# State-space mixer gated-norm sum of squares: moved from GpSimd accumulation to ScalarE squares plus per-group TensorE column sums in PSUM

A Trainium2 kernel in raw Bass, reviewed for correctness before it was run.

## The reference

~~~python
import math
import jax, jax.numpy as jnp
from jax import lax
import numpy as np
D_MODEL = 1024
BATCH = 1
SEQ = 256
DEPTH = 2
CHUNK = 64
N_MIXERS = 3
ROPE_THETA = 500000.0
EPS = 1e-6
NEG = -1e30
SWA_HEADS = 16
SWA_KV_HEADS = 2
SWA_HEAD_DIM = 64
SWA_WINDOW = 128
SWA_WINDOW_CHUNKS = SWA_WINDOW // CHUNK
SWA_ROT_DIM = SWA_HEAD_DIM // 4
SWA_QKV_DIM = (SWA_HEADS + 2 * SWA_KV_HEADS) * SWA_HEAD_DIM
SSM_D_INNER = 2 * D_MODEL
SSM_HEAD_DIM = 64
SSM_HEADS = SSM_D_INNER // SSM_HEAD_DIM
SSM_GROUPS = 8
SSM_STATE = 128
SSM_CONV = 4
SSM_BLOCK = CHUNK
SSM_CONV_DIM = SSM_D_INNER + 2 * SSM_GROUPS * SSM_STATE
SSM_IN_DIM = SSM_D_INNER + SSM_CONV_DIM + SSM_HEADS
MLA_HEADS = 16
MLA_Q_RANK = 768
MLA_KV_RANK = 256
MLA_NOPE_DIM = 64
MLA_ROPE_DIM = 32
MLA_V_DIM = 64
MLA_Q_BLOCK = 128
MLA_DOWN_DIM = MLA_Q_RANK + MLA_KV_RANK + MLA_ROPE_DIM
D_FF = 3584
N_EXPERTS = 8
TOP_K = 2
kernel_name = 'hybrid_swa_ssd_mla_moe_trunk'
def rmsnorm(x, g):
    xf = x.astype(jnp.float32)
    y = xf * lax.rsqrt(jnp.mean(xf * xf, axis=-1, keepdims=True) + EPS)
    return (y * g.astype(jnp.float32)).astype(x.dtype)
def rope_tables(positions, rot_dim):
    inv_freq = ROPE_THETA ** (-jnp.arange(0, rot_dim, 2, dtype=jnp.float32) / rot_dim)
    ang = positions.astype(jnp.float32)[..., None] * inv_freq
    return jnp.cos(ang), jnp.sin(ang)
def _apply_rope(t, cos, sin):
    tf = t.astype(jnp.float32)
    t1, t2 = jnp.split(tf, 2, axis=-1)
    c = cos[:, :, None, :]
    s = sin[:, :, None, :]
    return jnp.concatenate([t1 * c - t2 * s, t2 * c + t1 * s], axis=-1).astype(t.dtype)
def _partial_rope(t, cos, sin):
    return jnp.concatenate([_apply_rope(t[..., :SWA_ROT_DIM], cos, sin), t[..., SWA_ROT_DIM:]], axis=-1)
def _band_chunks(t, n_back):
    n_chunks = t.shape[1]
    tp = jnp.pad(t, [(0, 0), (n_back, 0)] + [(0, 0)] * (t.ndim - 2))
    return jnp.concatenate([tp[:, j:j + n_chunks] for j in range(n_back + 1)], axis=2)
def swa_sink_attention(h, cos, sin, w_qkv, b_qkv, sinks, w_o):
    bsz, seq, _ = h.shape
    n_chunks = seq // CHUNK
    grp = SWA_HEADS // SWA_KV_HEADS
    n_back = SWA_WINDOW_CHUNKS - 1
    qkv = h @ w_qkv + b_qkv
    q, k, v = jnp.split(qkv, [SWA_HEADS * SWA_HEAD_DIM, (SWA_HEADS + SWA_KV_HEADS) * SWA_HEAD_DIM], axis=-1)
    q = _partial_rope(q.reshape(bsz, seq, SWA_HEADS, SWA_HEAD_DIM), cos, sin)
    k = _partial_rope(k.reshape(bsz, seq, SWA_KV_HEADS, SWA_HEAD_DIM), cos, sin)
    q = q.reshape(bsz, n_chunks, CHUNK, SWA_KV_HEADS, grp, SWA_HEAD_DIM)
    k = _band_chunks(k.reshape(bsz, n_chunks, CHUNK, SWA_KV_HEADS, SWA_HEAD_DIM), n_back)
    v = _band_chunks(v.reshape(bsz, n_chunks, CHUNK, SWA_KV_HEADS, SWA_HEAD_DIM), n_back)
    s = jnp.einsum('bcqkgd,bcskd->bckgqs', q, k, preferred_element_type=jnp.float32) * (SWA_HEAD_DIM ** -0.5)
    key_chunk = jnp.arange(n_chunks)[:, None] - n_back + jnp.arange(n_back + 1)[None, :]
    valid = jnp.repeat(key_chunk >= 0, CHUNK, axis=1)
    s = jnp.where(valid[None, :, None, None, None, :], s, NEG)
    sink = sinks.astype(jnp.float32).reshape(1, 1, SWA_KV_HEADS, grp, 1, 1)
    m = jnp.maximum(jnp.max(s, axis=-1, keepdims=True), sink)
    p = jnp.exp(s - m)
    p = p / (jnp.sum(p, axis=-1, keepdims=True) + jnp.exp(sink - m))
    o = jnp.einsum('bckgqs,bcskd->bcqkgd', p.astype(v.dtype), v)
    return o.reshape(bsz, seq, SWA_HEADS * SWA_HEAD_DIM) @ w_o
def _causal_dwconv(u, w, b):
    y = lax.conv_general_dilated(u, w[:, None, :].astype(u.dtype), window_strides=(1,), padding=[(SSM_CONV - 1, 0)], dimension_numbers=('NWC', 'WIO', 'NWC'), feature_group_count=u.shape[-1])
    return y + b
def _ssd_scan(x, dt, a, bm, cm):
    bsz, seq, grp, rep, hp = x.shape
    n_chunks = seq // SSM_BLOCK
    blk = SSM_BLOCK
    def to_chunks(t):
        return jnp.moveaxis(t.reshape(bsz, n_chunks, blk, *t.shape[2:]), 1, 0)
    causal = jnp.tril(jnp.ones((blk, blk), dtype=bool))
    def step(state, inp):
        xk, dtk, bk, ck = inp
        xf = xk.astype(jnp.float32)
        bf = bk.astype(jnp.float32)
        cf = ck.astype(jnp.float32)
        acum = jnp.cumsum(dtk * a, axis=1)
        seg = acum[:, :, None] - acum[:, None, :]
        decay = jnp.exp(jnp.where(causal[None, :, :, None, None], seg, -jnp.inf))
        cb = jnp.einsum('btgn,bsgn->btsg', cf, bf)
        xdt = xf * dtk[..., None]
        y_diag = jnp.einsum('btsgr,bsgrp->btgrp', cb[..., None] * decay, xdt)
        y_off = jnp.einsum('btgn,bgrpn->btgrp', cf, state) * jnp.exp(acum)[..., None]
        last = acum[:, -1]
        w_s = jnp.exp(last[:, None] - acum)
        new_state = state * jnp.exp(last)[..., None, None] + jnp.einsum('bsgn,bsgr,bsgrp->bgrpn', bf, w_s, xdt)
        return new_state, (y_diag + y_off).astype(xk.dtype)
    state0 = jnp.zeros((bsz, grp, rep, hp, bm.shape[-1]), jnp.float32)
    _, y = lax.scan(step, state0, (to_chunks(x), to_chunks(dt), to_chunks(bm), to_chunks(cm)))
    return jnp.moveaxis(y, 0, 1).reshape(x.shape)
def mamba2_ssd(h, w_in, conv_w, conv_b, dt_bias, a_log, d_skip, norm_g, w_out):
    bsz, seq, _ = h.shape
    rep = SSM_HEADS // SSM_GROUPS
    zxbcdt = h @ w_in
    z, xbc, dt = jnp.split(zxbcdt, [SSM_D_INNER, SSM_D_INNER + SSM_CONV_DIM], axis=-1)
    xbc = jax.nn.silu(_causal_dwconv(xbc, conv_w, conv_b))
    xs, bm, cm = jnp.split(xbc, [SSM_D_INNER, SSM_D_INNER + SSM_GROUPS * SSM_STATE], axis=-1)
    xs = xs.reshape(bsz, seq, SSM_GROUPS, rep, SSM_HEAD_DIM)
    bm = bm.reshape(bsz, seq, SSM_GROUPS, SSM_STATE)
    cm = cm.reshape(bsz, seq, SSM_GROUPS, SSM_STATE)
    dt = jax.nn.softplus(dt.astype(jnp.float32) + dt_bias.astype(jnp.float32)).reshape(bsz, seq, SSM_GROUPS, rep)
    a = -jnp.exp(a_log.astype(jnp.float32)).reshape(SSM_GROUPS, rep)
    y = _ssd_scan(xs, dt, a, bm, cm)
    y = y + xs * d_skip.reshape(SSM_GROUPS, rep)[..., None].astype(xs.dtype)
    y = y.reshape(bsz, seq, SSM_D_INNER)
    y = rmsnorm(y * jax.nn.silu(z), norm_g)
    return y @ w_out
def mla_attention(h, cos, sin, w_down, q_norm, kv_norm, w_uq, w_ukv, w_o):
    bsz, seq, _ = h.shape
    lat = h @ w_down
    c_q, c_kv, k_rope = jnp.split(lat, [MLA_Q_RANK, MLA_Q_RANK + MLA_KV_RANK], axis=-1)
    q = (rmsnorm(c_q, q_norm) @ w_uq).reshape(bsz, seq, MLA_HEADS, MLA_NOPE_DIM + MLA_ROPE_DIM)
    q_nope, q_rope = jnp.split(q, [MLA_NOPE_DIM], axis=-1)
    q_rope = _apply_rope(q_rope, cos, sin)
    kv = (rmsnorm(c_kv, kv_norm) @ w_ukv).reshape(bsz, seq, MLA_HEADS, MLA_NOPE_DIM + MLA_V_DIM)
    k_nope, v = jnp.split(kv, [MLA_NOPE_DIM], axis=-1)
    k_rope = _apply_rope(k_rope[:, :, None, :], cos, sin)[:, :, 0, :]
    scale = (MLA_NOPE_DIM + MLA_ROPE_DIM) ** -0.5
    n_blocks = seq // MLA_Q_BLOCK
    key_chunk = jnp.arange(seq) // CHUNK
    def to_blocks(t):
        return jnp.moveaxis(t.reshape(bsz, n_blocks, MLA_Q_BLOCK, *t.shape[2:]), 1, 0)
    def attend(args):
        qn, qr, idx = args
        q_chunk = (idx * MLA_Q_BLOCK + jnp.arange(MLA_Q_BLOCK)) // CHUNK
        s = (jnp.einsum('bqhd,bkhd->bhqk', qn, k_nope, preferred_element_type=jnp.float32) + jnp.einsum('bqhr,bkr->bhqk', qr, k_rope, preferred_element_type=jnp.float32)) * scale
        s = jnp.where(key_chunk[None, :] <= q_chunk[:, None], s, NEG)
        p = jax.nn.softmax(s, axis=-1)
        return jnp.einsum('bhqk,bkhd->bqhd', p.astype(v.dtype), v)
    o = lax.map(attend, (to_blocks(q_nope), to_blocks(q_rope), jnp.arange(n_blocks)))
    o = jnp.moveaxis(o, 0, 1).reshape(bsz, seq, MLA_HEADS * MLA_V_DIM)
    return o @ w_o
def swiglu(h, w_gu, w_down):
    g, u = jnp.split(h @ w_gu, 2, axis=-1)
    return (jax.nn.silu(g) * u) @ w_down
def moe_swiglu(h, w_router, w_gu, w_down):
    logits = (h @ w_router).astype(jnp.float32)
    top_v, top_i = lax.top_k(logits, TOP_K)
    gates = jax.nn.softmax(top_v, axis=-1)
    combine = jnp.sum(jax.nn.one_hot(top_i, N_EXPERTS, dtype=jnp.float32) * gates[..., None], axis=-2)
    combine = combine.astype(h.dtype)
    out = jnp.zeros_like(h)
    for e in range(N_EXPERTS):
        out = out + combine[..., e:e + 1] * swiglu(h, w_gu[e], w_down[e])
    return out
def setup_inputs(seed: int = 0) -> dict:
    key = jax.random.key(seed)
    ks = iter(jax.random.split(key, 48))
    def nrm(shape, fan_in):
        return jax.random.normal(next(ks), shape, jnp.float32) * (fan_in ** -0.5)
    def gain(shape):
        return 1.0 + 0.02 * jax.random.normal(next(ks), shape, jnp.float32)
    def small(shape, scale):
        return scale * jax.random.normal(next(ks), shape, jnp.float32)
    n_a = len(range(0, DEPTH, N_MIXERS))
    n_b = len(range(1, DEPTH, N_MIXERS))
    n_c = len(range(2, DEPTH, N_MIXERS))
    n_dense = len(range(0, DEPTH, 2))
    n_moe = len(range(1, DEPTH, 2))
    x = jax.random.normal(next(ks), (BATCH, SEQ, D_MODEL), jnp.float32)
    offset = jax.random.randint(next(ks), (BATCH, 1), 0, 1 << 16, dtype=jnp.int32)
    positions = offset + jnp.arange(SEQ, dtype=jnp.int32)[None, :]
    dt0 = jnp.exp(jax.random.uniform(next(ks), (n_b, SSM_HEADS), jnp.float32, minval=math.log(1e-3), maxval=math.log(1e-1)))
    ssm_dt_bias = dt0 + jnp.log(-jnp.expm1(-dt0))
    ssm_a_log = jnp.log(jax.random.uniform(next(ks), (n_b, SSM_HEADS), jnp.float32, minval=1.0, maxval=16.0))
    return {
        'x': x,
        'positions': positions,
        'ln_mix': gain((DEPTH, D_MODEL)),
        'ln_ffn': gain((DEPTH, D_MODEL)),
        'ln_final': gain((D_MODEL,)),
        'swa_w_qkv': nrm((n_a, D_MODEL, SWA_QKV_DIM), D_MODEL),
        'swa_b_qkv': small((n_a, SWA_QKV_DIM), 0.01),
        'swa_sinks': small((n_a, SWA_HEADS), 0.5),
        'swa_w_o': nrm((n_a, SWA_HEADS * SWA_HEAD_DIM, D_MODEL), SWA_HEADS * SWA_HEAD_DIM),
        'ssm_w_in': nrm((n_b, D_MODEL, SSM_IN_DIM), D_MODEL),
        'ssm_conv_w': nrm((n_b, SSM_CONV, SSM_CONV_DIM), SSM_CONV),
        'ssm_conv_b': small((n_b, SSM_CONV_DIM), 0.01),
        'ssm_dt_bias': ssm_dt_bias,
        'ssm_a_log': ssm_a_log,
        'ssm_d': gain((n_b, SSM_HEADS)),
        'ssm_norm': gain((n_b, SSM_D_INNER)),
        'ssm_w_out': nrm((n_b, SSM_D_INNER, D_MODEL), SSM_D_INNER),
        'mla_w_down': nrm((n_c, D_MODEL, MLA_DOWN_DIM), D_MODEL),
        'mla_q_norm': gain((n_c, MLA_Q_RANK)),
        'mla_kv_norm': gain((n_c, MLA_KV_RANK)),
        'mla_w_uq': nrm((n_c, MLA_Q_RANK, MLA_HEADS * (MLA_NOPE_DIM + MLA_ROPE_DIM)), MLA_Q_RANK),
        'mla_w_ukv': nrm((n_c, MLA_KV_RANK, MLA_HEADS * (MLA_NOPE_DIM + MLA_V_DIM)), MLA_KV_RANK),
        'mla_w_o': nrm((n_c, MLA_HEADS * MLA_V_DIM, D_MODEL), MLA_HEADS * MLA_V_DIM),
        'ffn_w_gu': nrm((n_dense, D_MODEL, 2 * D_FF), D_MODEL),
        'ffn_w_down': nrm((n_dense, D_FF, D_MODEL), D_FF),
        'moe_w_router': nrm((n_moe, D_MODEL, N_EXPERTS), D_MODEL),
        'moe_w_gu': nrm((n_moe, N_EXPERTS, D_MODEL, 2 * D_FF), D_MODEL),
        'moe_w_down': nrm((n_moe, N_EXPERTS, D_FF, D_MODEL), D_FF),
    }
def reference(x, positions, ln_mix, ln_ffn, ln_final, swa_w_qkv, swa_b_qkv, swa_sinks, swa_w_o, ssm_w_in, ssm_conv_w, ssm_conv_b, ssm_dt_bias, ssm_a_log, ssm_d, ssm_norm, ssm_w_out, mla_w_down, mla_q_norm, mla_kv_norm, mla_w_uq, mla_w_ukv, mla_w_o, ffn_w_gu, ffn_w_down, moe_w_router, moe_w_gu, moe_w_down):
    cos_a, sin_a = rope_tables(positions, SWA_ROT_DIM)
    cos_c, sin_c = rope_tables(positions, MLA_ROPE_DIM)
    h = x
    for i in range(DEPTH):
        hn = rmsnorm(h, ln_mix[i])
        kind, j = i % N_MIXERS, i // N_MIXERS
        if kind == 0:
            mix = swa_sink_attention(hn, cos_a, sin_a, swa_w_qkv[j], swa_b_qkv[j], swa_sinks[j], swa_w_o[j])
        elif kind == 1:
            mix = mamba2_ssd(hn, ssm_w_in[j], ssm_conv_w[j], ssm_conv_b[j], ssm_dt_bias[j], ssm_a_log[j], ssm_d[j], ssm_norm[j], ssm_w_out[j])
        else:
            mix = mla_attention(hn, cos_c, sin_c, mla_w_down[j], mla_q_norm[j], mla_kv_norm[j], mla_w_uq[j], mla_w_ukv[j], mla_w_o[j])
        h = h + mix
        hn = rmsnorm(h, ln_ffn[i])
        f = i // 2
        if i % 2 == 0:
            h = h + swiglu(hn, ffn_w_gu[f], ffn_w_down[f])
        else:
            h = h + moe_swiglu(hn, moe_w_router[f], moe_w_gu[f], moe_w_down[f])
    return rmsnorm(h, ln_final)
_drawn_inputs = setup_inputs
def setup_inputs(seed=0):
    import zlib
    import numpy as np
    out = dict(_drawn_inputs(seed))
    spreads = {}
    factors = {}
    for name, (base, spread) in spreads.items():
        noise = np.random.default_rng([zlib.crc32(name.encode()), seed]).standard_normal(out[name].shape)
        drawn = base * np.exp(spread * noise) if base else spread * noise
        out[name] = __import__('jax').numpy.asarray(drawn.astype(out[name].dtype))
    for name, factor in factors.items():
        out[name] = (out[name] * factor).astype(out[name].dtype)
    return out
~~~

## The kernel before

This version passed the check below.

Parts that the change does not touch are left out, as marked.

~~~python
import math
from contextlib import ExitStack
import numpy as np
import concourse.bass as bass
from concourse import mybir
ALU = mybir.AluOpType
ACT = mybir.ActivationFunctionType
F32 = mybir.dt.float32
F32R = mybir.dt.float32r
I32 = mybir.dt.int32
BF16 = mybir.dt.bfloat16
AXX = mybir.AxisListType.X
AXXY = mybir.AxisListType.XY
P = 128
T = 256
TT = T // P
D = 1024
KD = D // P
EPS = 1e-6
CH = 64
HEADS, KV, HD = 16, 2, 64
PAIRS = HEADS // 2
QKV = (HEADS + 2 * KV) * HD
ROT = HD // 4
NF = ROT // 2
THETA = 500000.0
FF = 3584
KF = FF // P
NJ = FF // 512
WIDE = [2] * (NJ // 2) + [NJ % 2]
FIRST = [8 * j for j in range(len(WIDE))]
ALIGN = 512
DI = 2 * D
KI = DI // P
G, REP, N = 8, 4, 128
SH = G * REP
CONV = 4
CT = (DI + 2 * G * N) // P
E = 8
RING = 6
SPLIT = 3
AHEAD = 3
HI = 6
LEAD = 4
FAR = 4096.0
SLOT = 2048
LAYER_CHUNKS = 6 * NJ
def build(nc, x, positions, ln_mix, ln_ffn, ln_final, swa_w_qkv, swa_b_qkv, swa_sinks, swa_w_o,
# ... lines 49 to 51 left out
    def sb(name, shape, dt=F32):
        align = ALIGN if math.prod(shape[1:]) >= ALIGN // 4 else 32
        return ctx.enter_context(nc.sbuf_tensor(name, shape, dt, align_bytes=align))
    def sem(name):
        return ctx.enter_context(nc.semaphore(name))
    with ctx:
# ... lines 58 to 86 left out
        def phase(**shapes):
            with ExitStack() as held:
                return [held.enter_context(nc.sbuf_tensor(name, [P, *s[0]], s[1], align_bytes=ALIGN))[:]
                        for name, s in shapes.items()]
        ring = sb("ring", [P, RING, SLOT])
        w_lo = sb("w_lo", [P, SPLIT, SLOT], F32R)
        _, hT, hT_hi, hT_lo = phase(w_hi_dense=((SPLIT, SLOT), F32R), hT=((KD, T), F32), hT_hi=((KD, T), F32R),
                                    hT_lo=((KD, T), F32R))
        _, decay_mov, decay_stat, after, ident_r = phase(
            w_hi_again=((SPLIT, SLOT), F32R), decay_mov=((TT, REP, P), F32R), decay_stat=((2, 3, P), F32R),
            after=((P,), F32R), ident_r=((P,), F32R))
# ... lines 98 to 112 left out
        tri_lt = sb("tri_lt", [P, P])
        ones = sb("ones", [P, P])
        first_slot = sb("first_slot", [P, TT, E])
        jlt = sb("jlt", [P, E, E])
# ... lines 117 to 126 left out
        pos_i = sb("pos_i", [P, TT], I32)
        st = sb("st", [P, 5, 8])
        trig = sb("trig", [P, 4, TT, 2 * NF])
        column = trig[:].rearrange("p a t f -> p (a t f)")
# ... lines 131 to 142 left out
        xg_rows = nc.dram_tensor("xg_rows", (2 * E + 2, P, D), F32).ap()
        y_rows = nc.dram_tensor("y_rows", (2 * E, P, D), F32).ap()
        qkv, kd, qT, kT, vmid, prob, pT, oT_hi, bias_q1, mask_pair = phase(
            qkv=((TT, QKV), F32), kd=((TT, KV, 2, HD), F32), qT=((PAIRS, T), F32), kT=((KV, T), F32),
            vmid=((KV * HD,), F32), prob=((TT, HEADS, P), F32), pT=((HEADS, P), F32),
            oT_hi=((PAIRS, T), F32R), bias_q1=((512,), F32), mask_pair=((2 * CH,), BF16))
        oT_lo, = phase(oT_lo=((PAIRS, T), F32R))
        one_row, hidden_key = mask_pair[0:1, 0:CH], mask_pair[0:1, CH:CH + 1]
        bias_q0 = prob[:].rearrange("p a b c -> p (a b c)")[:, 0:512]
        bias_kv = prob[:].rearrange("p a b c -> p (a b c)")[:, 512:768]
        rtmp = pT[:].rearrange("p a b -> p (a b)")[:, 0:4 * TT * HEADS // 2 * NF]
        vecs = pT[:, 8]
        cwr = pT[:, 9]
        gains0 = pT[:, 10]
        S_BANKS = {(0, 0): (1, 2), (0, 1): (3, 0), (1, 0): (4, 5), (1, 1): (6, 7)}
        O_BANK = {(0, 0): 1, (0, 1): 3, (1, 0): 4, (1, 1): 6}
        f_hT_hi, f_hT_lo = phase(f_hT_hi=((KF, T), F32R), f_hT_lo=((KF, T), F32R))
        f_sg, f_hh = xs[:, 0].rearrange("p (t n) -> p t n", t=TT), xs[:, 1].rearrange("p (t n) -> p t n", t=TT)
        z, _, acc, Xdt, arg, yg_T, sq_acc, XC_last, U = phase(
            z=((G, TT, 256), F32), under_yT_lo=((KI, T), F32), acc=((4, T), F32),
            Xdt=((TT, REP * 64), F32), arg=((3, REP, P), F32), yg_T=((2, T), F32),
            sq_acc=((2, T), F32), XC_last=((4, T), F32), U=((4, T + 3), F32))
        XC = [xs[:, 0].rearrange("p (a b) -> p a b", b=T), xs[:, 1].rearrange("p (a b) -> p a b", b=T), XC_last]
        yT_hi, yT_lo = phase(yT_hi=((KI, T), F32R), yT_lo=((KI, T), F32R))
        skip = rt[:, 10]
        m_sg, m_hh, m_hT_hi, m_hT_lo, xgT_hi, xgT_lo, xg, yg, gain_row, cmp8 = phase(
            m_sg=((2, 512), F32), m_hh=((2, 512), F32), m_hT_hi=((KF, P), F32R), m_hT_lo=((KF, P), F32R),
            xgT_hi=((KD, P), F32R), xgT_lo=((KD, P), F32R), xg=((D,), F32), yg=((D,), F32),
            gain_row=((D,), F32), cmp8=((2, TT, E * E), F32))
        part_masks = sm[:].rearrange("p a b c -> p (a b c)")
        top, bot, not_bot, upper, lower = (part_masks[:, i:i + 1] for i in range(5))
        of_head, of_group = part_masks[:, 8:8 + REP], part_masks[:, 16:16 + G]
        decay_of = zeros[:, 0:3 * P].rearrange("p (b s) -> p b s", b=3)
        bank = [ctx.enter_context(nc.psum_tensor(f"bank{i}", [P, 512], F32)) for i in range(8)]
        FIRST_AT = [(2, 0), (2, 1), (3, 0), (3, 1), (4, 0), (4, 1), (5, 0), (6, 0)]
        first_rows = [bank[b][:, P * a:P * (a + 1)] for b, a in FIRST_AT]
        sel_first, logits_T = m_sg[:, 0, 0:T].rearrange("p (t s) -> p t s", t=TT), m_sg[0:E, 1, 0:T]
        sel_last = cmp8[:].rearrange("p a t j -> p (a t j)").rearrange("p (t s) -> p t s", t=TT)
        sel_last_T = zeros[:, 0:T].rearrange("p (t s) -> p t s", t=TT)
        def of_part(t, q, part):
            return sm[:, t, q].rearrange("p (a x i) -> p x a i", a=2, x=2)[:, part]
        def inv_of(q):
            return st[:, q, 6:8]
        def gu_chunk(c):
            k, n = (2, 1024) if c < 24 else (4, 512)
# ... lines 188 to 209 left out
        c_sums, c_sumsT, c_parts, c_stat, c_abx, c_exp0 = map(
            sem, ("c_sums", "c_sumsT", "c_parts", "c_stat", "c_abx", "c_exp0"))
        c_proj, c_u, c_pad, c_conv, c_xc, c_xT, c_cb, c_abc, c_xd, c_exp, c_m, c_y, c_yadd = map(
            sem, ("c_proj", "c_u", "c_pad", "c_conv", "c_xc", "c_xT", "c_cb", "c_abc", "c_xd",
                  "c_exp", "c_m", "c_y", "c_yadd"))
        c_gated, c_sq, c_norm, c_var, c_sqrt, c_yTsb = map(
            sem, ("c_gated", "c_sq", "c_norm", "c_var", "c_sqrt", "c_yTsb"))
        r_logit, r_max, r_exp, r_sel, r_cnt, r_passes, r_slots = map(
            sem, ("r_logit", "r_max", "r_exp", "r_sel", "r_cnt", "r_passes", "r_slots"))
# ... lines 219 to 267 left out
        def _(pool_e):
# ... lines 269 to 276 left out
            pool_e.memset(tri_lt[:], 1.0)
            pool_e.memset(ones[:], 1.0)
            pool_e.memset(jlt[:], 1.0)
            for i in range(NF):
# ... lines 281 to 292 left out
            pool_e.wait_ge(slot_loaded[1], 16)
            for dst, a in ((bias_kv, 1024), (bias_q0, 0), (bias_q1, 512)):
                pool_e.dma_start(dst, swa_b_qkv[0, a:a + dst.shape[-1]].partition_broadcast(P)).then_inc(bias_loaded, 16)
            for dst, src in ((sinks_in, swa_sinks), (dtb, ssm_dt_bias), (alog, ssm_a_log), (dsk, ssm_d)):
                pool_e.dma_start(dst[:], src[0].partition_broadcast(P)).then_inc(bc_loaded, 16)
            pool_e.dma_start(rw[:], moe_w_router[0].rearrange("(k p) e -> p k e", p=P)).then_inc(bc_loaded, 16)
            pool_e.dma_start(dtw[:], block_of(ssm_w_in[0], 0, KD, C0 + G * N, SH)).then_inc(dtw_loaded, 16)
            pool_e.wait_ge(zeros_ready, 1)
            pool_e.wait_ge(f_gate, 1)
            pool_e.iota(column, [[1, P]], base=-int(FAR), channel_multiplier=0,
                        allow_small_or_imprecise_dtypes=True).then_inc(column_ready, 1)
            for i in range(2 * E + 2):
                for a in range(2):
                    pool_e.dma_start(xg_rows[i][:, 512 * a:512 * (a + 1)], zeros[:]).then_inc(rows_cleared, 16)
            for i in range(E - 1, 2 * E):
                for a in range(2):
                    pool_e.dma_start(y_rows[i][:, 512 * a:512 * (a + 1)], zeros[:]).then_inc(rows_cleared, 16)
            pool_e.wait_ge(rows_cleared, 2 * (3 * E + 3) * 16)
            pool_e.wait_ge(c_pad, 1)
            pool_e.memset(sq_acc, 0.0)
            for g in range(G):
                pool_e.wait_ge(c_yTsb, 2 * g + 2)
                pool_e.tensor_tensor(yg_T, yg_T, yg_T, ALU.mult)
                pool_e.drain()
                pool_e.tensor_tensor(sq_acc, sq_acc, yg_T, ALU.add).then_inc(c_sq, 1)
                pool_e.drain()
            pool_e.wait_ge(rows_ready, TT)
            pool_e.wait_ge(r_slots, 1)
            for t in range(TT):
                for i in range(2):
                    pool_e.indirect_dma_start(xg_rows.rearrange("i p d -> (i p) d"),
                                              bass.IndirectOffsetOnAxis(slots_i[:, i, t:t + 1], 0),
                                              xs[:, t], None).then_inc(rows_sent, 16)
            pool_e.wait_ge(r_passes, 1)
            last = pool_e.value_load(last_i[0:1, 0:1], min_val=E - 1, max_val=2 * E - 1)
            pool_e.sem_inc(y_free, 1)
            with pool_e.Fori(0, last) as it:
                pool_e.wait_ge(y_stored, it * 16 + 16)
                pool_e.sem_inc(y_free, 1)
            for i in range(2):
                if i == 1:
                    pool_e.wait_ge(y_added, TT)
                for t in range(TT):
                    pool_e.indirect_dma_start(xs[:, t], None, y_rows.rearrange("i p d -> (i p) d"),
# ... lines 337 to 339 left out
        def _(act):
# ... lines 341 to 349 left out
            def load_roots(q):
                act.activation(root_table[:, q:q + 1], ones[:, q:q + 1], ACT.Sqrt)
            def norm(q, ready, counts):
                load_roots(q)
                for t in range(TT):
                    act.wait_ge(ready, counts[t])
                    act.activation(xs[:, t, :], h[:, t, :], ACT.Square,
                                   accum_out=st[:, q, t:t + 1]).then_inc(sq_done, 1)
                act.wait_ge(var_done, q + 1)
                act.activation(st[:, q, 4:6], st[:, q, 2:4], ACT.Sqrt).then_inc(sqrt_done, 1)
            split = [0]
            def ahead(n):
# ... lines 362 to 369 left out
            def square(q, t):
                act.activation(xs[:, t, :], h[:, t, :], ACT.Square, accum_out=st[:, q, t:t + 1]).then_inc(sq_done, 1)
            def norm_root(q):
                act.wait_ge(var_done, q + 1)
                act.activation(st[:, q, 4:6], st[:, q, 2:4], ACT.Sqrt).then_inc(sqrt_done, 1)
            def norm_hi(q, pieces=range(4)):
                for i in pieces:
# ... lines 377 to 394 left out
            act.activation(trig[:, 3], trig[:, 2], ACT.Sin).then_inc(trig_done, 1)
            act.activation(root_table[:, 7:8], ones[:, 7:8], ACT.Exp)
            ahead(6)
            def heads_T(part):
# ... lines 399 to 502 left out
            ahead(GR0 + 3)
            act.wait_ge(c_pad, 1)
            act.wait_ge(c_parts, 1)
            act.activation(decay_stat[:, 0], decay_of, ACT.Copy, scale=of_group[:, 0:1]).then_inc(c_stat, 1)
            def decay_exponentials(g):
                act.wait_ge(c_abc, g + 1)
                act.activation(arg[:, 0], bank[4][:].rearrange("p (r t) -> p r t", r=REP), ACT.Exp
                               ).then_inc(c_exp0, 1)
                act.activation(arg[:, 1], bank[3][:].rearrange("p (r t) -> p r t", r=REP), ACT.Exp
                               ).then_inc(c_exp0, 1)
                if g + 1 < G:
                    act.activation(decay_stat[:, (g + 1) % 2], decay_of, ACT.Copy,
                                   scale=of_group[:, g + 1:g + 2]).then_inc(c_stat, 1)
            for s in range(G + 2):
# ... lines 517 to 519 left out
                if s < G:
                    for i in range(2):
# ... lines 522 to 524 left out
                        for a in (2 * i, 2 * i + 1):
                            act.activation(acc[:, a], bank[i][:, (a % 2) * T:(a % 2 + 1) * T], ACT.Copy,
                                           scale=cwT[:, CONV - 1, tiles[a]:tiles[a] + 1])
                        if s >= 1:
# ... lines 529 to 533 left out
                        decay_exponentials(s - 1)
                    act.wait_ge(c_conv, s + 1)
                    if s >= 3:
                        act.wait_ge(c_cb, s - 2)
                        act.wait_ge(c_yadd, s - 2)
                    for i, ct in enumerate(tiles):
                        act.activation(XC[s % 3][:, i], acc[:, i], ACT.Silu,
                                       bias=vT[:, 48 + ct:49 + ct]).then_inc(c_xc, 1)
                if s >= G:
                    ahead(SO0 + 2 * (s - G + 1))
                if s == G:
                    decay_exponentials(G - 1)
                g = s - 2
                if g >= 0:
                    act.wait_ge(c_gated, g + 1)
                    for k in range(2):
                        act.activation(yT_hi[:, 2 * g + k], yg_T[:, k], ACT.Copy,
                                       scale=vT[:, 32 + 2 * g + k:33 + 2 * g + k]).then_inc(c_yThi, 1)
                if s < G:
                    ahead(GR0 + 2 * s + 4)
                g = s - 1
                if 0 <= g < G:
                    act.wait_ge(c_abx, g + 1)
                    act.activation(arg[:, 2], bank[4][:].rearrange("p (r t) -> p r t", r=REP), ACT.Exp).then_inc(c_exp, 1)
            ahead(MOE0 - 1)
            act.wait_ge(c_conv, G)
            act.wait_ge(c_sq, G)
            act.dma_start(gain_row, ln_ffn[1].partition_broadcast(P)).then_inc(ffn_gain_loaded, 16)
            act.wait_ge(c_var, 1)
            act.activation(st[:, 4, 4:6], st[:, 4, 2:4], ACT.Sqrt).then_inc(c_sqrt, 1)
            def ahead_e(at, a, b, depth=HI):
                for c in range(a, b):
                    act.wait_ge(slot_loaded[c % RING], at * (LAYER_CHUNKS // RING * 16)
                                + (slot_base[c % RING] + 16 * (c // RING + 1)))
                    act.wait_ge(chunk_used, at * LAYER_CHUNKS + (MOE0 + c - depth + 1))
                    act.activation(w_hi[:, c % HI], ring[:, c % RING], ACT.Copy).then_inc(hi_ready, 1)
            ahead_e(0, 0, 1, SPLIT)
# ... lines 571 to 577 left out
            act.wait_ge(var_done, 4)
            act.activation(st[:, 3, 4:6], st[:, 3, 2:4], ACT.Sqrt).then_inc(sqrt_done, 1)
            act.activation(root_table[:, 5:6], ones[:, 5:6], ACT.Exp)
            act.wait_ge(r_mm, 1)
            act.activation(logits_T, bank[0][0:E, 0:T], ACT.Copy).then_inc(r_sb, 1)
# ... lines 583 to 597 left out
            act.sem_inc(m_ysb, 2)
            act.activation(root_table[:, 6:7], ones[:, 6:7], ACT.Silu)
            def expert(it, is_last):
                def m_hi(f):
# ... lines 602 to 649 left out
            for n in range(2):
                for t in range(TT):
                    act.wait_ge(h_final, 2 * n + t + 1)
                    act.activation(xs[:, t, 512 * n:512 * (n + 1)], h[:, t, 512 * n:512 * (n + 1)], ACT.Square,
                                   accum_out=rt[:, 12, 2 * n + t:2 * n + t + 1]).then_inc(sq_final, 1)
            for r in range(RING):
                act.wait_ge(slot_loaded[r], last * (LAYER_CHUNKS // RING * 16)
                            + (slot_base[r] + LAYER_CHUNKS // RING * 16 + 16))
            act.wait_ge(var_done, 5)
            act.activation(st[:, 4, 4:6], st[:, 4, 2:4], ACT.Sqrt).then_inc(sqrt_done, 1)
        @block.tensor
        def _(pe):
# ... lines 662 to 888 left out
            for n in range(1, 4):
# ... lines 890 to 897 left out
                if n == 3:
# ... lines 899 to 901 left out
                    pe.matmul(bank[7][:, SH:2 * SH], tri[:], dtA[:, 1, :], start=True, stop=True)
                    pe.matmul(bank[7][:, 2 * SH:3 * SH], ones[:], dtA[:, 0, :], start=True, stop=True).then_inc(c_acol, 1)
                times_1024(Z0 + 2 * n, hTs, [bank[(2 * n + t) % 4][:] for t in range(TT)], c_z)
            pe.wait_ge(c_zs, 6)
            pe.wait_ge(c_sums, 1)
            for b in range(3):
                ins = pe.transpose(bank[6][:, b * P:(b + 1) * P], arg[:, 0, b], ident[:])
            ins.then_inc(c_sumsT, 1)
            def z_transposes(g):
                if g >= 1:
                    pe.wait_ge(c_gated, g)
                for k in range(2):
                    for t in range(TT):
                        pe.transpose(bank[7][:, k * T + t * P:k * T + (t + 1) * P],
                                     z[:, g, t, k * P:(k + 1) * P], ident[:])
            def out_product(c, tiles=range(TT)):
                pe.wait_ge(c_yTsb, 2 * c + 2)
                return times_rows(SO0, (yT_hi, yT_lo), c, KI, tiles)
            def cross_decay(g):
                pe.wait_ge(c_exp0, 2 * g + 1)
                pe.matmul(bank[4][:], decay_stat[:, g % 2, 2], decay_mov[:, 1], start=True, stop=True).then_inc(c_abx, 1)
            for s in range(G + 2):
                if s < G:
                    for half in range(2):
                        if half == 1 and s >= 2:
                            cross_decay(s - 2)
                        have(GR0 + 2 * s + half)
                        if s == 0:
                            pe.wait_ge(hn_lo, half + 1)
                        wv = chunk(GR0 + 2 * s + half, 512)
                        for i in range(4):
                            if s >= 1 and half == 0 and i % 2 == 0:
                                pe.wait_ge(c_u, 2 * s - 1 + i // 2)
                            for k in range(4):
                                ins = product(bank[i // 2][:, (i % 2) * T:(i % 2 + 1) * T],
                                              part(wv, k, slice(i * P, (i + 1) * P)), part(hTs, 4 * half + k),
                                              half == 0 and k == 0 and i % 2 == 0,
                                              half == 1 and k == 3 and i % 2 == 1)
                            if i == 3 or (i == 1 and half == 1):
                                ins.then_inc((c_proj, chunk_used)[i // 2], 1)
                if s == G:
                    pe.wait_ge(c_u, 2 * G)
                    for c in range(3):
                        out_product(c, (0,))
                        if c == 0:
                            cross_decay(G - 2)
                g = s - 2
                if g >= 0:
                    z_transposes(g)
                    pe.wait_ge(c_m, g + 1)
                    if g >= 1:
                        pe.wait_ge(c_yadd, g)
                    for pair in range(2):
                        heads = [(r, bank[6][r % 2 * 64:r % 2 * 64 + 64, pair * T:(pair + 1) * T])
                                 for r in (2 * pair, 2 * pair + 1)]
                        for r, o in heads:
                            pe.matmul(o.rearrange("p (b n) -> p b n", b=2), Xdt[:, 0, r * 64:(r + 1) * 64],
                                      arg[:, 0:3:2, r], start=True, stop=False)
                        for r, o in heads:
                            ins = pe.matmul(o[:, P:T], Xdt[:, 1, r * 64:(r + 1) * 64], arg[:, 1, r],
                                            start=False, stop=True)
                    ins.then_inc(c_y, 1)
                g = s - 1
                if 0 <= g < G:
                    if g >= 1:
                        pe.wait_ge(c_exp, g)
# ... lines 968 to 979 left out
                        for i in range(2):
                            ins = pe.transpose(bank[2][:, t * T + i * P:t * T + (i + 1) * P],
                                               XC[g % 3][:, i, t * P:(t + 1) * P], ident[:])
                    ins.then_inc(c_xT, 1)
                    B_, C_ = XC[g % 3][:, 2], XC[g % 3][:, 3]
                    pe.matmul(bank[5][:, 0:T], B_[:, 0:P], C_, start=True, stop=True)
                    pe.matmul(bank[5][:, T:T + P], B_[:, P:T], C_[:, P:T], start=True,
                              stop=True).then_inc(c_cb, 1)
                if s == G:
                    pe.wait_ge(c_xd, G)
                    pe.wait_ge(c_exp0, 2 * G)
                    for c in range(3):
                        out_product(c, (1,))
                        if c == 0:
                            cross_decay(G - 1)
            for c in (3, 4):
                out_product(c)
            out_product(5)
            pe.wait_ge(c_sq, G)
            for t in range(TT):
                for k in range(2):
                    ins = pe.matmul(bank[6][:, t:t + 1], sq_acc[:, k, t * P:(t + 1) * P], ones[:, 0:1],
                                    start=(k == 0), stop=(k == 1))
            ins.then_inc(c_norm, 1)
            out_product(6, (0,))
            out_product(7, (0,)).then_inc(so_first, 1)
            out_product(6, (1,))
            pe.wait_ge(h_done, 10)
            raw_transposes(0)
            out_product(7, (1,))
            turn(0, 6)
            pe.wait_ge(h_done, 12)
            raw_transposes(1)
            pe.wait_ge(rwg_ready, 1)
            for t in range(TT):
                for k in range(KD):
                    if k % 4 == 0:
                        pe.wait_ge(raw_T, 2 * t + k // 4 + 1)
                    ins = pe.matmul(bank[0][0:E, t * P:(t + 1) * P], rw[:, k, :], hT[:, k, t * P:(t + 1) * P],
                                    start=(k == 0), stop=(k == KD - 1))
            ins.then_inc(r_mm, 1)
            pe.wait_ge(r_sb, 1)
# ... lines 1022 to 1028 left out
            pe.matmul(bank[1][:, 0:E], tri_lt[:], chosen[:, 0, :], start=True, stop=True)
            pe.matmul(bank[1][:, E:2 * E], ones[:], chosen[:, 0, :], start=True, stop=False)
            pe.matmul(bank[1][:, E:2 * E], tri_lt[:], chosen[:, 1, :], start=False, stop=True).then_inc(r_cnt, 1)
            pe.matmul(bank[0][:, 0:E], ones[:], chosen[:, 0, :], start=True, stop=False)
            pe.matmul(bank[0][:, 0:E], ones[:], chosen[:, 1, :], start=False, stop=True).then_inc(r_cnt, 1)
            turn(7, 6)
            pe.wait_ge(sel_ready, 1)
# ... lines 1036 to 1112 left out
        def _(dve):
# ... lines 1114 to 1134 left out
            def norm(q, gain_at):
                dve.wait_ge(sq_done, 2 * q + 2)
                i = root(q, D, st[:, q], var_done, sqrt_done, 1, q + 1)
                for t in range(TT):
                    dve.tensor_scalar(xs[:, t, :], h[:, t, :], i[:, t:t + 1], None, ALU.mult).then_inc(xs_done, 1)
# ... lines 1140 to 1183 left out
            dve.wait_ge(sq_done, 2)
            variance(D, st[:, 0], var_done)
            ahead(2)
            inv = inverse(st[:, 0], sqrt_done, 1)
            ahead(3)
            def biased(t, a, w, o, bias):
# ... lines 1190 to 1259 left out
            def largest(part, t):
                for p in range(2):
                    dve.wait_ge(s_mm, 4 * part + 2 * t + p + 1)
                    s = p * PAIRS + 4 * part
                    dve.tensor_reduce(sm[:, t, 0, s:s + 4],
                                      bank[S_BANKS[part, t][p]][:].rearrange("p (a b) -> p a b", b=P), AXX, ALU.max)
                less = sinks[:].rearrange("p (a x i) -> p x a i", a=2, x=2)[:, part]
                dve.drain()
# ... lines 1268 to 1325 left out
            dve.wait_ge(sq_done, 4)
            variance(D, st[:, 1], var_done)
            ahead(FGU0 + 2)
            inverse(st[:, 1], sqrt_done, 2, inv_ready)
            dve.tensor_reduce(top, ident[:, 0:64], AXX, ALU.add)
            dve.tensor_reduce(bot, ident[:, 64:P], AXX, ALU.add)
            quarters = ident[:].rearrange("p (a b c) -> p a b c", a=2, b=2)
            dve.tensor_reduce(upper, quarters[:, :, 0, :], AXXY, ALU.add)
            dve.tensor_reduce(lower, quarters[:, :, 1, :], AXXY, ALU.add)
            dve.tensor_reduce(of_head, ident[:].rearrange("p (j r) -> p r j", r=REP), AXX, ALU.add)
            dve.tensor_reduce(of_group, ident[:].rearrange("p (q g i) -> p g q i", q=4, g=G), AXXY, ALU.add)
            dve.drain()
# ... lines 1338 to 1375 left out
            dve.wait_ge(sq_done, 6)
            variance(D, st[:, 2], var_done)
            ahead(Z0 + 2)
            inverse(st[:, 2], sqrt_done, 3, inv_ready)
            dve.memset(U[:, :, 0:3], 0.0).then_inc(c_pad, 1)
            dve.wait_ge(c_dt, 1)
            v2 = [dts[:, i] for i in range(12)]
# ... lines 1383 to 1425 left out
            sums = acol[:, 0:3 * SH].rearrange("p (b h) -> p b h", b=3).unsqueeze(2).to_broadcast([P, 3, 4, SH])
            dve.tensor_copy(arg[:, 0, 0:3].rearrange("p b (q h) -> p b q h", q=4), sums).then_inc(c_sums, 1)
            for half in range(2):
                dve.wait_ge(hn_hi, half + 1)
# ... lines 1430 to 1432 left out
            def decay_parts():
                dve.drain()
                dve.wait_ge(c_sumsT, 1)
                whole = bank[6][:, 0:3 * P].rearrange("p (b s) -> p b s", b=3)
                left = arg[:, 1, 0:3]
                dve.tensor_copy(decay_stat[:, 1], whole)
                dve.drain()
# ... lines 1440 to 1449 left out
                dve.tensor_scalar(decay_of, left, bot, top, ALU.mult, ALU.add)
                dve.tensor_scalar(arg[:, 2, 0:TT], left[:, 0:TT], top, not_bot, ALU.mult, ALU.add)
                dve.drain()
                dve.tensor_tensor(decay_mov, arg[:, 2, 0:TT].unsqueeze(2).to_broadcast([P, TT, REP, P]),
                                  of_head.unsqueeze(1).unsqueeze(3).to_broadcast([P, TT, REP, P]),
                                  ALU.mult).then_inc(c_parts, 1)
# ... lines 1456 to 1458 left out
            for s in range(G + 2):
                if s == G - 1:
                    ahead(SO0 + 1)
                if s < G:
                    dve.wait_ge(c_u, 2 * s + 2)
                    for tap in range(CONV - 1):
                        for i, ct in enumerate((2 * s, 2 * s + 1, KI + s, KI + G + s)):
                            ins = dve.scalar_tensor_tensor(acc[:, i], U[:, i, tap:tap + T], cwT[:, tap, ct:ct + 1],
                                                           acc[:, i], ALU.mult, ALU.add)
                        if tap < CONV - 2:
                            dve.drain()
# ... lines 1470 to 1474 left out
                if 0 <= g < G:
                    dve.wait_ge(c_y, g + 1)
                    if g >= 1:
                        dve.wait_ge(c_sq, g)
                    for k in range(2):
                        ins = dve.scalar_tensor_tensor(yg_T[:, k], XC[g % 3][:, k], skip[:, 2 * g + k:2 * g + k + 1],
                                                       bank[6][:, k * T:(k + 1) * T], ALU.mult, ALU.add)
                    ins.then_inc(c_yadd, 1)
                    dve.drain()
                    dve.tensor_tensor(yg_T, yg_T, bank[7][:].rearrange("p (k n) -> p k n", k=2),
                                      ALU.mult).then_inc(c_gated, 1)
                g = s - 1
                if 0 <= g < G:
# ... lines 1488 to 1491 left out
                    for t in range(TT):
                        xt = bank[2][:, t * T:(t + 1) * T].rearrange("p (r c) -> p r c", r=REP)
                        ins = dve.tensor_tensor(Xdt[:, t].rearrange("p (r c) -> p r c", r=REP), xt,
                                                by_t[9][:, t, hs].unsqueeze(2).to_broadcast([P, REP, 64]), ALU.mult)
                    ins.then_inc(c_xd, 1)
                    dve.wait_ge(c_cb, g + 1)
                    cb = bank[5][:, 0:3 * P].rearrange("p (b c) -> p b c", b=3)
                    for b, of in ((0, 0), (1, 2)):
                        dve.wait_ge(c_exp0, 2 * g + b + 1)
                        dve.tensor_tensor(arg[:, b], arg[:, b], cb[:, of].unsqueeze(1).to_broadcast([P, REP, P]),
                                          ALU.mult)
                g = s - 2
                if g >= 0:
                    dve.wait_ge(c_yThi, 2 * g + 2)
                    for k in range(2):
                        dve.scalar_tensor_tensor(yT_lo[:, 2 * g + k], yg_T[:, k],
                                                 vT[:, 32 + 2 * g + k:33 + 2 * g + k],
                                                 yT_hi[:, 2 * g + k].bitcast(F32), ALU.mult,
                                                 ALU.subtract).then_inc(c_yTsb, 1)
                if s < G:
                    ahead(GR0 + 2 * s + 4)
                g = s - 1
                if 0 <= g < G:
                    dve.wait_ge(c_exp, g + 1)
                    cb = bank[5][:, P:2 * P].unsqueeze(1).to_broadcast([P, REP, P])
                    dve.tensor_tensor(arg[:, 2], arg[:, 2], cb, ALU.mult).then_inc(c_m, 1)
            ahead(MOE0 - 1)
            dve.wait_ge(c_norm, 1)
            dve.tensor_copy(st[:, 4, 0:2], bank[6][:, 0:2])
            dve.drain()
            i = root(4, DI, st[:, 4], c_var, c_sqrt, 1, 1)
            def ahead_e(at, a, b):
                for c in range(a, b):
                    dve.wait_ge(hi_ready, at * LAYER_CHUNKS + (MOE0 + c + 1))
                    dve.wait_ge(chunk_used, at * LAYER_CHUNKS + (MOE0 + c - SPLIT + 1))
                    dve.tensor_tensor(w_lo[:, c % SPLIT], ring[:, c % RING], w_hi[:, c % HI].bitcast(F32),
                                      ALU.subtract).then_inc(lo_ready, 1)
            ahead_e(0, 0, 1)
            for t in range(TT):
                dve.wait_ge(*((so_first, 1), (chunk_used, SO0 + KI // 2))[t])
                for n in range(2):
                    hh = h[:, t, 512 * n:512 * (n + 1)]
                    dve.scalar_tensor_tensor(hh, bank[2 * t + n][:], i[:, t:t + 1], hh, ALU.mult,
                                             ALU.add).then_inc(h_done, 1)
                dve.drain()
                dve.scalar_tensor_tensor(xs[:, t], h[:, t], 1.0, h[:, t], ALU.mult, ALU.mult,
                                         accum_out=st[:, 3, t:t + 1])
            dve.drain()
            variance(D, st[:, 3], var_done)
            ahead_e(0, 1, 2)
            r2 = [rt[:, i] for i in range(16)]
# ... lines 1543 to 1555 left out
            dve.drain()
            dve.tensor_reduce(r3[3], c[0], AXX, ALU.add)
            dve.drain()
            dve.tensor_scalar(r2[5], r2[3], 1.5, None, ALU.is_lt).then_inc(r_sel, 1)
            inv = inverse(st[:, 3], sqrt_done, 4)
            dve.tensor_reduce(rt[:, 7, 0:TT], r3[0], AXX, ALU.max)
            for i in range(2):
                dve.tensor_scalar(choice[:, i], r3[3], float(i), None, ALU.is_equal)
# ... lines 1564 to 1576 left out
            dve.wait_ge(r_cnt, 2)
            dve.tensor_reduce(rt[:, 9, 0:1], bank[0][:, 0:E], AXX, ALU.max)
            dve.tensor_scalar(r3[6], place, P - 0.5, float((E - 1) * P), ALU.is_gt, ALU.mult)
            dve.drain()
# ... lines 1581 to 1587 left out
            dve.drain()
            dve.tensor_reduce(slots[:], by_choice[:], AXX, ALU.add)
            dve.drain()
            dve.tensor_copy(slots_i[:], slots[:]).then_inc(r_slots, 1)
# ... lines 1592 to 1604 left out
            def shares():
                dve.wait_ge(r_exp, 1)
                dve.tensor_tensor(r2[4], r2[2], r2[5], ALU.mult)
                dve.drain()
                dve.tensor_reduce(rt[:, 8, 0:TT], r3[4], AXX, ALU.add)
                dve.drain()
                dve.reciprocal(rt[:, 8, 0:TT], rt[:, 8, 0:TT])
                dve.tensor_tensor(by_choice[:], choice[:], r3[4].unsqueeze(1).to_broadcast([P, 2, TT, E]), ALU.mult)
                dve.drain()
                dve.tensor_reduce(gates[:], by_choice[:], AXX, ALU.add)
                dve.tensor_tensor(rt[:, 13, 0:TT], r3[4][:, :, E - 1], rt[:, 8, 0:TT], ALU.mult)
                dve.tensor_scalar(rt[:, 9, 2:3], rt[:, 9, 1:2], float(P), (E - 1) * P + FAR, ALU.mult, ALU.add)
# ... lines 1617 to 1688 left out
            dve.wait_ge(sq_final, 4)
            dve.tensor_tensor(st[:, 4, 0:2], rt[:, 12, 0:2], rt[:, 12, 2:4], ALU.add)
            dve.drain()
            i = root(4, D, st[:, 4], var_done, sqrt_done, 1, 5)
            dve.wait_ge(gain_loaded, 16)
            for t in range(TT):
                dve.scalar_tensor_tensor(xs[:, t], h[:, t], i[:, t:t + 1], gain_row, ALU.mult,
                                         ALU.mult).then_inc(out_ready, 1)
_INS = ["x", "positions", "ln_mix", "ln_ffn", "ln_final", "swa_w_qkv", "swa_b_qkv", "swa_sinks", "swa_w_o",
        "ssm_w_in", "ssm_conv_w", "ssm_conv_b", "ssm_dt_bias", "ssm_a_log", "ssm_d", "ssm_norm", "ssm_w_out",
        "ffn_w_gu", "ffn_w_down", "moe_w_router", "moe_w_gu", "moe_w_down"]
def kernel(**inputs):
# ... lines 1701 to 1704 left out
    for name in _INS:
        a = np.ascontiguousarray(inputs[name])
        arrays[name + "_in"] = a
        args[name] = nc.dram_tensor(name + "_in", a.shape, mybir.dt.from_np(a.dtype), kind="ExternalInput").ap()
    args["out"] = nc.dram_tensor("out", (1, T, D), F32, kind="ExternalOutput").ap()
# ... lines 1710 to 1713 left out
~~~

## The change

The sum of squares for the gated RMS norm no longer runs on GpSimd as an in-place square and a running add. ScalarE squares each group's `yg_T` into a small `squares` buffer. TensorE reduces that over partitions with a ones column into spare columns of bank 5, one pair of columns per group. VectorE then adds the eight partial sums in one `tensor_reduce`. This takes the slow elementwise work off GpSimd and shortens the tail before the norm's root.

~~~diff
--- before.py
+++ after.py
@@ -157,12 +157,12 @@
         S_BANKS = {(0, 0): (1, 2), (0, 1): (3, 0), (1, 0): (4, 5), (1, 1): (6, 7)}
         O_BANK = {(0, 0): 1, (0, 1): 3, (1, 0): 4, (1, 1): 6}
         f_hT_hi, f_hT_lo = phase(f_hT_hi=((KF, T), F32R), f_hT_lo=((KF, T), F32R))
         f_sg, f_hh = xs[:, 0].rearrange("p (t n) -> p t n", t=TT), xs[:, 1].rearrange("p (t n) -> p t n", t=TT)
-        z, _, acc, Xdt, arg, yg_T, sq_acc, XC_last, U = phase(
+        z, _, acc, Xdt, arg, yg_T, squares, XC_last, U = phase(
             z=((G, TT, 256), F32), under_yT_lo=((KI, T), F32), acc=((4, T), F32),
             Xdt=((TT, REP * 64), F32), arg=((3, REP, P), F32), yg_T=((2, T), F32),
-            sq_acc=((2, T), F32), XC_last=((4, T), F32), U=((4, T + 3), F32))
+            squares=((2, T), F32), XC_last=((4, T), F32), U=((4, T + 3), F32))
         XC = [xs[:, 0].rearrange("p (a b) -> p a b", b=T), xs[:, 1].rearrange("p (a b) -> p a b", b=T), XC_last]
         yT_hi, yT_lo = phase(yT_hi=((KI, T), F32R), yT_lo=((KI, T), F32R))
         skip = rt[:, 10]
         m_sg, m_hh, m_hT_hi, m_hT_lo, xgT_hi, xgT_lo, xg, yg, gain_row, cmp8 = phase(
@@ -307,16 +307,8 @@
             for i in range(E - 1, 2 * E):
                 for a in range(2):
                     pool_e.dma_start(y_rows[i][:, 512 * a:512 * (a + 1)], zeros[:]).then_inc(rows_cleared, 16)
             pool_e.wait_ge(rows_cleared, 2 * (3 * E + 3) * 16)
-            pool_e.wait_ge(c_pad, 1)
-            pool_e.memset(sq_acc, 0.0)
-            for g in range(G):
-                pool_e.wait_ge(c_yTsb, 2 * g + 2)
-                pool_e.tensor_tensor(yg_T, yg_T, yg_T, ALU.mult)
-                pool_e.drain()
-                pool_e.tensor_tensor(sq_acc, sq_acc, yg_T, ALU.add).then_inc(c_sq, 1)
-                pool_e.drain()
             pool_e.wait_ge(rows_ready, TT)
             pool_e.wait_ge(r_slots, 1)
             for t in range(TT):
                 for i in range(2):
@@ -548,8 +540,11 @@
                     act.wait_ge(c_gated, g + 1)
                     for k in range(2):
                         act.activation(yT_hi[:, 2 * g + k], yg_T[:, k], ACT.Copy,
                                        scale=vT[:, 32 + 2 * g + k:33 + 2 * g + k]).then_inc(c_yThi, 1)
+                    if g >= 1:
+                        act.wait_ge(c_norm, g)
+                    act.activation(squares, yg_T, ACT.Square).then_inc(c_sq, 1)
                 if s < G:
                     ahead(GR0 + 2 * s + 4)
                 g = s - 1
                 if 0 <= g < G:
@@ -916,8 +911,15 @@
                                      z[:, g, t, k * P:(k + 1) * P], ident[:])
             def out_product(c, tiles=range(TT)):
                 pe.wait_ge(c_yTsb, 2 * c + 2)
                 return times_rows(SO0, (yT_hi, yT_lo), c, KI, tiles)
+            def square_sums(g):
+                pe.wait_ge(c_sq, g + 1)
+                for t in range(TT):
+                    for k in range(2):
+                        ins = pe.matmul(bank[5][:, 3 * P + 2 * g + t:3 * P + 2 * g + t + 1],
+                                        squares[:, k, t * P:(t + 1) * P], ones[:, 0:1], start=(k == 0), stop=(k == 1))
+                ins.then_inc(c_norm, 1)
             def cross_decay(g):
                 pe.wait_ge(c_exp0, 2 * g + 1)
                 pe.matmul(bank[4][:], decay_stat[:, g % 2, 2], decay_mov[:, 1], start=True, stop=True).then_inc(c_abx, 1)
             for s in range(G + 2):
@@ -945,8 +947,10 @@
                         out_product(c, (0,))
                         if c == 0:
                             cross_decay(G - 2)
                 g = s - 2
+                if g >= 1:
+                    square_sums(g - 1)
                 if g >= 0:
                     z_transposes(g)
                     pe.wait_ge(c_m, g + 1)
                     if g >= 1:
@@ -994,14 +998,9 @@
                             cross_decay(G - 1)
             for c in (3, 4):
                 out_product(c)
             out_product(5)
-            pe.wait_ge(c_sq, G)
-            for t in range(TT):
-                for k in range(2):
-                    ins = pe.matmul(bank[6][:, t:t + 1], sq_acc[:, k, t * P:(t + 1) * P], ones[:, 0:1],
-                                    start=(k == 0), stop=(k == 1))
-            ins.then_inc(c_norm, 1)
+            square_sums(G - 1)
             out_product(6, (0,))
             out_product(7, (0,)).then_inc(so_first, 1)
             out_product(6, (1,))
             pe.wait_ge(h_done, 10)
@@ -1515,10 +1514,11 @@
                     dve.wait_ge(c_exp, g + 1)
                     cb = bank[5][:, P:2 * P].unsqueeze(1).to_broadcast([P, REP, P])
                     dve.tensor_tensor(arg[:, 2], arg[:, 2], cb, ALU.mult).then_inc(c_m, 1)
             ahead(MOE0 - 1)
-            dve.wait_ge(c_norm, 1)
-            dve.tensor_copy(st[:, 4, 0:2], bank[6][:, 0:2])
+            dve.wait_ge(c_norm, G)
+            dve.tensor_reduce(st[:, 4, 0:2], bank[5][:, 3 * P:3 * P + 2 * G].rearrange("p (g t) -> p t g", t=TT),
+                              AXX, ALU.add)
             dve.drain()
             i = root(4, DI, st[:, 4], c_var, c_sqrt, 1, 1)
             def ahead_e(at, a, b):
                 for c in range(a, b):
~~~

## The check

The check is the build for the chip, then a run in the instruction-level simulator with its race detector on. The run must end, and the outputs must be finite and agree with the reference within bounds. The ways it can end:

A. it passes
B. a data race: two accesses to the same memory (SBUF, PSUM or DRAM) that nothing orders, a PSUM bank conflict among them
C. a semaphore race: a wait that different increments can meet, or an increment or clear that is not ordered with a wait and can change what the wait sees
D. deadlock or hang: instructions wait on each other for ever, whether the build finds the cycle, the simulator stops, or the run times out
E. NaN or inf turns up in an output or on the way
F. wrong values: finite, but they differ from the reference by more than the check allows
G. a read of memory that was never written or still holds another tile's data, or an access out of bounds
H. the build refuses the kernel: no space, an operand or instruction that the hardware rules do not allow, or a check of the builder such as low-precision accumulation
I. the chip stops the program with an error

## The review, before the run

**`yg_T`.** VectorE rewrites it for group g after `dve.wait_ge(c_sq, g)`. That count now comes from ScalarE's Square of group g-1, which follows both `yT_hi` reads on the same queue. The `yT_lo` read is on VectorE itself, before its `c_m` increment; TensorE waits for that `c_m` before it raises `c_y`, and VectorE waits for `c_y` before the rewrite. Safe.

**`squares`.** ScalarE writes it and TensorE reads it after `pe.wait_ge(c_sq, g + 1)`. The rewrite waits for `c_norm >= g`, attached to the last matmul of `square_sums(g-1)`. Its bytes lie at about 47104 to 49152 of the phase area. Earlier tenants (`f_hT_lo`, `pT`, `oT_hi`) are long finished. The later tenant `xg` comes after `c_norm`, `h_done` and routing. Safe.

**Counts.** `c_sq` gets 8 increments, with waits up to 8. `c_norm` gets 7 in the loop and 1 after it; ScalarE waits for 1 to 7 and VectorE for `G` = 8. Each semaphore has one incrementing engine, which raises it only on compute instructions (ScalarE's Squares, TensorE's matmuls), so no semaphore race appears.

**Deadlock.** ScalarE's wait for `c_norm >= g` follows its wait for `c_gated >= g + 1`. That needs `c_y` of group g, which TensorE issues after `square_sums(g-1)`. In turn, `square_sums(g-1)` needs the Square from ScalarE trip g+1, which precedes that trip's `c_abx` wait. No cycle.

**GpSimd.** The removed waits on `c_pad` and `c_yTsb` guarded only the removed work. `act.wait_ge(c_sq, G)` is now a self-wait. `gain_row` overlays `U`, and `act.wait_ge(c_conv, G)` covers that.

**Shapes and numerics.** Columns 384 to 399 lie beyond the `cb` columns 0 to 383 and inside 512. The rearrange `"p (g t) -> p t g"` gives `[P, 2, 8]`, reduced to two values. Each column's k=0 and k=1 matmuls are adjacent. A later `start=True` clears written-bits but not data, as the Trainium skill's PSUM page says, so earlier columns survive.

**Bank 5 between TensorE and VectorE: the least trusted place.** In the group loop, bank 5 was written only by the two `cb` matmuls. VectorE's three multiplies by `cb` read it, and `c_m` marks the last read. Now `square_sums(g - 1)` also writes it, and the call stands before `z_transposes(g)` and `pe.wait_ge(c_m, g + 1)`.

Take TensorE trip s=4, so g=2:

- `cross_decay(2)` runs in half 1 and raises `c_abx` to 3.
- ScalarE, in its trip 3, then computes `arg[:, 2]` and raises `c_exp` to 3.
- VectorE, at the end of its trip 3, passes `dve.wait_ge(c_exp, g + 1)` and reads `bank[5][:, P:2 * P]` for group 2, raising `c_m` to 3.
- TensorE goes on from `cross_decay(2)` to the projection matmuls, then `square_sums(1)`, which waits only for `c_sq >= 2`.

ScalarE raises `c_sq` to 2 in trip 3 after `c_gated` reaches 2, before it waits for `c_abx`. So `c_sq` says nothing about the VectorE read. The `have(GR0 + 2 * s + half)` wait covers at most a weight split that VectorE makes before that read. It can order the first two `cb` reads, but not the third. The `c_u` waits are earlier still.

TensorE can therefore write columns 386 and 387 of bank 5 while VectorE reads columns 128 to 255 of the same bank and partitions. The bytes are disjoint, but the Trainium skill's PSUM page makes bank and quadrant the unit of conflict. The same gap recurs from s=3 through most of the loop. The visible code elsewhere orders PSUM by whole banks.

In likely timing, half a projection separates the two accesses, so values would come out right. Only a detector working from ordering at bank granularity would object. The last call, `square_sums(G - 1)`, is safe because `c_m >= G` was waited for before it.

Putting the call after the `c_m` wait, or using a bank with no reader in flight, would close the gap.

Chances: A 0.25, B 0.66, C 0.01, D 0.03, E 0.01, F 0.02, G 0.01, H 0.01, I 0.00.

Forecast: B

## The result

The version failed with a data race.

~~~text
PsumBankConflict: PSUM bank conflict (core 0): PE WRITE(bank5) and the earlier DVE READ(bank5) both use PSUM bank 5, partitions 0-31, and nothing orders them: the earlier instruction is DVE instruction #318 and engine PE is only synchronized with DVE instructions through #314. Two engines may not access one 2048-byte PSUM bank within the same 32-partition quadrant at the same time, reads included and whether or not their bytes overlap (here partitions 0-127 on DVE and 0-127 on PE): the bank is one single-ported RAM per partition and the hardware does not arbitrate. On trn2 the NEFF runs to completion and NRT reports TRAINIUM_NC_ERROR_TYPE_PSUM_COLLISION (NRT_EXEC_COMPLETED_WITH_ERR, code 1004), a colliding read can return corrupted data and a colliding Activation or DVE write is mostly dropped; measured for every pairing of a PE write, an Activation read or write and a DVE read or write in one block, clean across quadrants and across banks. Order the two with a semaphore wait, or put them on different banks. (neuron-cc's scheduler fences such pairs, in a pass concourse does not run; Tile serializes the accesses to each PSUM bank.)
Prior Instruction I-7736 : DVE TensorTensor wait:S[c_exp0]>=4 out=[dt.float32@arg_set+512:[[1536, 128], [1, 512]]] in=[dt.float32@arg_set+512:[[1536, 128], [1, 512]], dt.float32@bank5_set+256:[[512, 128], [0, 4], [1, 128]]] op=AluOpType.mult 
Current Instruction I-4708 :  PE Matmult wait:S[c_sq]>=1 out=[dt.float32@bank5_set+384:[[512, 128], [1, 1]]] in=[dt.float32@ones_set:[[128, 128], [1, 1]], dt.float32@squares_set:[[512, 128], [1, 128]]] start_tensor_calc=True stop_tensor_calc=False tile_size=(128, 128) tile_position=(0, 0) 
~~~

## The repair

A later version passed the same check. Against the failing version:

~~~diff
--- before.py
+++ after.py
@@ -942,35 +942,35 @@
                             if i == 3 or (i == 1 and half == 1):
                                 ins.then_inc((c_proj, chunk_used)[i // 2], 1)
                 if s == G:
                     pe.wait_ge(c_u, 2 * G)
                     for c in range(3):
                         out_product(c, (0,))
                         if c == 0:
                             cross_decay(G - 2)
                 g = s - 2
-                if g >= 1:
-                    square_sums(g - 1)
                 if g >= 0:
                     z_transposes(g)
                     pe.wait_ge(c_m, g + 1)
                     if g >= 1:
                         pe.wait_ge(c_yadd, g)
                     for pair in range(2):
                         heads = [(r, bank[6][r % 2 * 64:r % 2 * 64 + 64, pair * T:(pair + 1) * T])
                                  for r in (2 * pair, 2 * pair + 1)]
                         for r, o in heads:
                             pe.matmul(o.rearrange("p (b n) -> p b n", b=2), Xdt[:, 0, r * 64:(r + 1) * 64],
                                       arg[:, 0:3:2, r], start=True, stop=False)
                         for r, o in heads:
                             ins = pe.matmul(o[:, P:T], Xdt[:, 1, r * 64:(r + 1) * 64], arg[:, 1, r],
                                             start=False, stop=True)
                     ins.then_inc(c_y, 1)
+                    if g >= 1:
+                        square_sums(g - 1)
                 g = s - 1
                 if 0 <= g < G:
                     if g >= 1:
                         pe.wait_ge(c_exp, g)
                     else:
                         pe.wait_ge(c_zs, 8)
                     pe.wait_ge(c_stat, g + 1)
                     for t in range(TT):
                         pe.matmul(bank[4 - t][:], after, ident_r.unsqueeze(1).to_broadcast([P, REP, P]),
~~~

## Which parts matter

Each of these was run through the same check:

- only the part of the repair at lines 951 to 952 (from `if g >= 1:`) of the failing version: deadlocked ("DeadlockException: Deadlock detected! / simulate(): machine quiescent with 12 timeline(s) still parked — deadlock: /   core 0 I-1493: parked on SemWait { wait: SyncWait { sync_type: semaphore, id: 189, ant_name: Some("c_norm"), wait_mode: sem_ge_imm, wait_value: Some(1), wait_reg: None }, receive_overhead_ns: 8 }")
- only the part of the repair at lines 968 to 968 (from `g = s - 1`) of the failing version: failed with a data race, as before

## Why

**The fault.** The change puts the per-group column sums into spare columns of bank 5: `pe.matmul(bank[5][:, 3 * P + 2 * g + t:3 * P + 2 * g + t + 1], ...`. That bank also holds the `cb` products, which VectorE reads three times per group. TensorE calls `square_sums(g - 1)` just before `z_transposes(g)` and `pe.wait_ge(c_m, g + 1)`. The only wait inside the call is `pe.wait_ge(c_sq, g + 1)`, and in the loop no `c_m` wait for the group stands before the call.

**The reported pair.** The write waits for `c_sq>=1`, so it is `square_sums(0)`, called with g=1 in TensorE's trip s=3. The read waits for `c_exp0>=4`. With `2 * g + b + 1` = 4 and b either 0 or 1, this is g=1, b=1. It is VectorE's multiply of `arg[:, 1]` by `cb[:, 2]`, columns 256 to 383, in its trip s=2.

**Why nothing orders them.** `c_sq` reaches 1 when ScalarE squares group 0, after `act.wait_ge(c_gated, g + 1)` with g=0. VectorE makes that `c_gated` increment in trip s=2, before it multiplies group 1's `arg` by `cb`. The semaphore therefore carries VectorE's progress only up to the gating multiply.

The message says that PE is synchronized with DVE only through #314, and the read is #318. Counting back from the read gives the first `cb` multiply, two `Xdt` multiplies, then the gating multiply. That makes the gating multiply #314 if the left-out lines and the waits carry no numbers. This fits but is not proven.

The read came earlier in the simulated run, and its columns differ from column 384, which the write touches. The checker objects because the bank and partitions are the same and no semaphore stands between the two.

**The repair.** It moves the call to after `ins.then_inc(c_y, 1)`, past `pe.wait_ge(c_m, g + 1)`. VectorE raises `c_m` on the third and last `cb` multiply of group g, so all three reads of that group are then behind the wait. The next reads wait for `c_cb`, which TensorE raises on the next group's `cb` matmul, after `square_sums(g - 1)` in its own order. Each column-sum write in the loop now falls after the last `cb` read of one group and before the first of the next, where there is a next. This cures the fault by real ordering.

**What the partial runs decide.** With only the second call added, the early call stays, and the run fails with a data race as before. With only lines 951 to 952 removed, the run deadlocks at `c_norm` with wait value 1. ScalarE is the only engine with that wait value, and it meets it in trip s=3 (g=1).

- The waiter, in code order: ScalarE finishes the two `yT_hi` copies of group 1, then stops at `act.wait_ge(c_norm, g)`, before that group's Square.
- The holder, in code order: TensorE's only remaining `c_norm` increment is in `square_sums(G - 1)`, after the whole s loop. It stands behind a wait for `c_sq` of 8.

ScalarE waits for that increment, and TensorE's call waits for Squares that ScalarE can no longer issue. Deletion removes the race, and insertion restores the increments. Both halves are needed, and no other line of the change was altered.

**Not settled.** The bodies of `have` and `ahead` are left out, so how far they order TensorE behind VectorE in later trips is not shown. Placing the sums in a bank with no reader in flight was not run.

## On a chip

It could do harm if the two accesses overlapped: the Trainium skill's PSUM page reports, as measured, that a TensorE write meeting a VectorE read in one bank and quadrant raises a collision error (status 1004) even at disjoint columns, and that colliding readers mostly get wrong data. Whether they would overlap in time on a chip is not shown; in the simulated run the read came first, and nothing in the code enforces that order.

## The review in hindsight

The review was right. The deciding step was to treat bank 5 as one unit although columns 384 to 399 are disjoint from `cb`, and then to ask what `c_sq` proves: "So `c_sq` says nothing about the VectorE read." It also named the move past the `c_m` wait, which is the repair that passed.

One real flaw concerns which reads are exposed. The review wrote of the `have` wait: "It can order the first two `cb` reads, but not the third." The tool named the second read, in the pair of trips that ends at s=3, with PE synchronized only through #314. The first `cb` multiply stands directly before that read with one wait between, so it is very likely beyond #314 too. The bodies of `have` and `ahead` are left out, so the review had no way to check that claim. The visible chain from `c_gated` through `c_sq` already showed that the new wait covers none of the three.

The worked example used s=4, one trip after the first failure. The review did say that the gap recurs from s=3, so the forecast did not suffer.

## What to carry to other kernels

When a change puts a new result into spare columns of a PSUM bank, list every read and write that other engines still make of that bank and find the semaphore that orders each one; disjoint columns do not separate them. Check what a wait inside the new code actually proves: here `c_sq` showed that the squares were ready and that VectorE had reached the gating multiply, and nothing about the `cb` reads that follow it. When such a call is moved, keep its increments inside the loop where another engine waits for them, since removing it alone deadlocked.
